# A change to a kernel

A Trainium2 kernel in Tile. Each change is traced through the code before it is run; then its result is given, and at the end why.

## The inputs

From the reference program:

~~~python
D_MODEL = 1024
BATCH = 1
SEQ = 256
DEPTH = 2
DEC_BATCH = 1
DEC_SEQ = 256
PAST_LEN = 128
N_META = 16
GRID_W = 64
BLOCK = 128
PAD = BLOCK - N_META
RET_HEADS = 4
RET_QK_DIM = 128
RET_V_DIM = 256
ATT_HEADS = 8
ATT_KV_HEADS = 2
ATT_HEAD_DIM = 128
D_FF = ((8 * D_MODEL + 3 * 256 - 1) // (3 * 256)) * 256
ROPE_BASE = 10000.0
NORM_EPS = 1e-6
RET_QK_W = RET_HEADS * RET_QK_DIM
RET_V_W = RET_HEADS * RET_V_DIM
ATT_Q_W = ATT_HEADS * ATT_HEAD_DIM
ATT_KV_W = ATT_KV_HEADS * ATT_HEAD_DIM
IN_SPLITS = (RET_QK_W, RET_QK_W, RET_V_W, RET_V_W, ATT_Q_W, ATT_KV_W, ATT_KV_W, D_MODEL, D_MODEL)
IN_WIDTH = RET_QK_W * 2 + RET_V_W * 2 + ATT_Q_W + ATT_KV_W * 2 + D_MODEL * 2
kernel_name = "hybrid_retention_gqa_encoder"
_drawn_inputs = setup_inputs
def setup_inputs(seed: int = 0) -> dict:
    key = jax.random.key(seed)
    ks = jax.random.split(key, 20)
    nrm = jax.random.normal
    base_decay = 5.0 + jnp.arange(RET_HEADS, dtype=jnp.float32)
    return {
        'x_prompt': nrm(ks[0], (BATCH, SEQ, D_MODEL), jnp.float32),
        'x_sample': nrm(ks[1], (DEC_BATCH, DEC_SEQ, D_MODEL), jnp.float32),
        'meta_tokens': nrm(ks[2], (N_META, D_MODEL), jnp.float32),
        'norm_mix': 1.0 + 0.02 * nrm(ks[3], (DEPTH, D_MODEL), jnp.float32),
        'w_in': nrm(ks[4], (DEPTH, D_MODEL, IN_WIDTH), jnp.float32) * D_MODEL ** -0.5,
        'ret_decay': base_decay[None, None, :] + 0.1 * nrm(ks[5], (DEPTH, 2, RET_HEADS), jnp.float32),
        'q_norm': 1.0 + 0.02 * nrm(ks[6], (DEPTH, ATT_HEAD_DIM), jnp.float32),
        'k_norm': 1.0 + 0.02 * nrm(ks[7], (DEPTH, ATT_HEAD_DIM), jnp.float32),
        'w_ret_o': nrm(ks[8], (DEPTH, RET_V_W, D_MODEL), jnp.float32) * RET_V_W ** -0.5,
        'w_att_o': nrm(ks[9], (DEPTH, ATT_Q_W, D_MODEL), jnp.float32) * ATT_Q_W ** -0.5,
        'w_out': nrm(ks[10], (DEPTH, D_MODEL, D_MODEL), jnp.float32) * D_MODEL ** -0.5,
        'norm_ffn': 1.0 + 0.02 * nrm(ks[11], (DEPTH, D_MODEL), jnp.float32),
        'w_ffn_in': nrm(ks[12], (DEPTH, D_MODEL, 2 * D_FF), jnp.float32) * D_MODEL ** -0.5,
        'w_ffn_out': nrm(ks[13], (DEPTH, D_FF, D_MODEL), jnp.float32) * D_FF ** -0.5,
        'norm_final': 1.0 + 0.02 * nrm(ks[14], (D_MODEL,), jnp.float32),
    }
def setup_inputs(seed=0):
    import zlib
    import numpy as np
    out = dict(_drawn_inputs(seed))
    spreads = {}
    factors = {'norm_mix': 2.756, 'q_norm': 8.0, 'k_norm': 8.0, 'norm_ffn': 2.759, 'norm_final': 2.874}
    for name, (base, spread) in spreads.items():
        noise = np.random.default_rng([zlib.crc32(name.encode()), seed]).standard_normal(out[name].shape)
        drawn = base * np.exp(spread * noise) if base else spread * noise
        out[name] = __import__('jax').numpy.asarray(drawn.astype(out[name].dtype))
    for name, factor in factors.items():
        out[name] = (out[name] * factor).astype(out[name].dtype)
    return out
~~~

## The kernel

This version passes the check below.

~~~python
import math
from contextlib import ExitStack
import numpy as np
import concourse.bass as bass
import concourse.tile as tile
from concourse import mybir
from concourse.masks import make_identity
F32 = mybir.dt.float32
F16 = mybir.dt.float16
I32 = mybir.dt.int32
F32R = mybir.dt.float32r
AF = mybir.ActivationFunctionType
ALU = mybir.AluOpType
AX = mybir.AxisListType
PSUM = bass.MemoryType.PSUM
DRAM = bass.MemoryType.DRAM
P = 128
D = 1024
KT = 8
S = 256
M = 16
N = S + M
DEPTH = 2
DFF = 2816
NF = DFF // P
EPS = 1e-6
QSC = 128.0 ** -0.5
GROUPS = ((0, 8), (8, 15), (15, 22))
DW = 16 + 128 + 272
BOTH, WARM, NSOLO = 2, 14, (4, 2)
NST, NK = 3, 4
NWK = ((8, 0, 5), (4, 2, 5))
NAO = ((2, 0, 2), (2, 2, 2), (2, 0, 2), (2, 2, 0))
NW, AHEAD, NTMP, NLIN = 4, 2, ((8, 0), (4, 4)), 3
DV, DS, DT, DO, DR, DN = 1, 3, 3, 2, 2, 1
FQ = (((2, 2), (2, 2), (2, 2), (1, 2), (1, 1), (1, 1), (1, 1), (1, 0)),
      ((4,), (4,), (4,), (4,), (4,), (2,), (2,), (2,)))
W_IN = {}
for _n, _c in (("rq", 4), ("rk", 4), ("rv", 8), ("rg", 8), ("aq", 8), ("ak", 2), ("av", 2), ("gr", 8), ("ga", 8)):
    W_IN[_n] = sum(c for _, c in W_IN.values())
    W_IN[_n] = (W_IN[_n], _c)
W_IN = {k: o for k, (o, _) in W_IN.items()}
NCST = (2 * DEPTH + 1) * KT + 2 * DEPTH + DEPTH * 8
KCH = ((16, 128, 0), (144, 128, 1))
def tables():
    f = np.float32
    lin = np.arange(64, dtype=f) * (f(1) / f(63))
    lin[-1] = 1
    ret_inv = np.power(10000.0, -lin.astype(np.float64)).astype(f)
    ax_inv = (10000.0 ** (-np.arange(32, dtype=np.float64) * 2.0 / 64)).astype(f)
    pos = np.arange(N, dtype=f)
    ra = (pos[:, None] * ret_inv[None, :]).astype(f)
    zeros = np.zeros(M, f)
    rows = np.concatenate([zeros, np.repeat(np.arange(S // 64, dtype=f), 64)])
    cols = np.concatenate([zeros, np.tile(np.arange(64, dtype=f), S // 64)])
    rowa = (rows[:, None] * ax_inv[None, :]).astype(f)
    cola = (cols[:, None] * ax_inv[None, :]).astype(f)
    def cs(a):
        a = a.astype(np.float64).T
        return np.cos(a).astype(f), np.sin(a).astype(f)
    c, s = cs(ra)
    tab = [np.concatenate([c, c]), np.concatenate([s, -s])]
    cr, sr = cs(rowa)
    cc, sc = cs(cola)
    tab += [np.concatenate([cr, cr, cc, cc]), np.concatenate([-sr, sr, -sc, sc])]
    rope = np.ascontiguousarray(np.stack(tab, axis=1))
    w = np.arange(DW, dtype=f)[None, :] - f(144) - np.arange(P, dtype=f)[:, None]
    rel = np.ascontiguousarray(np.stack([np.maximum(w, 0), np.maximum(-w, 0)], axis=1))
    return rope.astype(f), rel.astype(np.float16)
def hybrid_kernel(tc, ctx, a, y_dram):
    nc = tc.nc
    V, A, T, G = nc.vector, nc.scalar, nc.tensor, nc.gpsimd
    const = ctx.enter_context(tc.tile_pool(name="const", bufs=1))
    act = ctx.enter_context(tc.tile_pool(name="act", bufs=1))
    wts = ctx.enter_context(tc.tile_pool(name="wts", bufs=1))
    rows = ctx.enter_context(tc.tile_pool(name="rows", bufs=1))
    sml = ctx.enter_context(tc.tile_pool(name="sml", bufs=24))
    psl = ctx.enter_context(tc.tile_pool(name="psl", bufs=NLIN, space=PSUM))
    pss = ctx.enter_context(tc.tile_pool(name="pss", bufs=1, space=PSUM))
    psa = ctx.enter_context(tc.tile_pool(name="psa", bufs=6 - NLIN, space=PSUM))
    dpool = ctx.enter_context(tc.tile_pool(name="dpool", bufs=1, space=DRAM))
    def f32(t):
        return t.bitcast(F32)
    def lin(name="lin"):
        return psl.tile([P, 512], F32, tag="lin", name=name)
    def att(name="att"):
        return psa.tile([P, 512], F32, tag="att", name=name)
    def tmpt(name):
        return E["tmp"].tile([P, N], F32, tag="t", name=name, bufs=E["nt"][0])
    def small(name, w=1):
        return sml.tile([P, w], F32, tag="s", name=name)
    def grid(tag, dtype, pool=act, n=KT):
        t = pool.tile([P, n, 2, N], dtype, tag=tag, name=tag)
        return [t[:, :, 0], t[:, :, 1], t[:, :, :, M:]]
    def at(g, s, j, c0):
        return g[s][:, j] if s == BOTH else g[s][:, j, c0:]
    def of(ps, s, c0):
        return ps.rearrange("p (s n) -> p s n", s=2) if s == BOTH else ps[:, c0:N]
    def scratch(name, s, c0):
        if s == BOTH:
            return E["tmp"].tile([P, 2, S], F32, tag="t2", name=name, bufs=E["nt"][1])
        return tmpt(name)[:, c0:]
    def tab(i, s, c0, q=slice(None)):
        if s == BOTH:
            t = rope[q, i, M:].unsqueeze(1)
            return t.to_broadcast([t.shape[0], 2, S])
        return rope[q, i, c0:]
    E = {"h": grid("f", F32)}
    def open_tmp(l):
        if l:
            E["ct"].close()
        E["ct"], E["nt"] = ExitStack(), NTMP[l]
        E["tmp"] = E["ct"].enter_context(tc.tile_pool(name=f"tmp{l}", bufs=1))
    open_tmp(0)
    cst = const.tile([P, NCST], F32, name="cst")
    rope = const.tile([P, 4, N], F32, name="rope")
    nc.gpsimd.dma_start(cst, a["cst"])
    ident = const.tile([P, P], F32, name="ident")
    ones = const.tile([P, P], F32, name="ones")
    V.memset(ones, 1.0)
    make_identity(nc, ident)
    lnscb = const.tile([P, 1], F32, name="lnscb")
    V.memset(lnscb, math.log(QSC))
    ng = (2 * DEPTH + 1) * KT
    gains = cst[:, :ng].rearrange("p (g k) -> p g k", k=KT)
    qkg = cst[:, ng:ng + 2 * DEPTH]
    dec = cst[:, ng + 2 * DEPTH:]
    v80s = [const.tile([80, P], F32R, name=f"v80_{i}") for i in range(5)]
    p80s = [const.tile([80, N], F32R, name=f"p80_{i}") for i in range(2)]
    pm80s = [const.tile([80, 64], F32R, name=f"pm80_{i}") for i in range(2)]
    for t in v80s + p80s + pm80s:
        G.memset(f32(t), 0.0)
    turn = {"v": 0, "p": 0, "m": 0}
    def nxt(kind, ring):
        turn[kind] += 1
        return ring[(turn[kind] - 1) % len(ring)]
    lg = const.tile([P, DEPTH * 8], F32, name="lg")
    def decays():
        A.activation(lg, dec, AF.Exp, scale=-math.log(2.0))
        V.tensor_scalar(lg, lg, -1.0, 1.0, ALU.mult, ALU.add)
        A.activation(lg, lg, AF.Ln)
    def unit_ap(key):
        l, kind, j = key
        if kind == "ao":
            return a["w_att_o"][l, j], KT
        if kind == "ro":
            return a["w_ret_o"][l, j], KT
        if kind == "wo":
            return a["w_out"][l, j], KT
        if kind == "fa":
            return a["w_ffn_in"][l, j], KT
        if kind == "fu":
            return a["w_ffn_in"][l, NF + j], KT
        if kind[:2] == "fo":
            f0, f1 = GROUPS[int(kind[2:])]
            return a["w_ffn_out"][l, j][:, f0:f1], f1 - f0
        return a["w_in"][l, W_IN[kind] + j], KT
    wq, wready = [], {}
    def prefetch(n):
        while len(wready) < min(n, len(wq)):
            key = wq[len(wready)]
            ap, kt = unit_ap(key)
            wh = wts.tile([P, KT, P], F32R, tag="wh", name="wh", bufs=NW)
            wl = wts.tile([P, KT, P], F32R, tag="wl", name="wl", bufs=NW)
            for k in range(0, kt, NK):
                n = min(NK, kt - k)
                st = wts.tile([P, NK, P], F32, tag="st", name="wst", bufs=NST)
                nc.sync.dma_start(st[:, :n], ap[:, k:k + n])
                A.copy(wh[:, k:k + n], st[:, :n])
                V.tensor_tensor(wl[:, k:k + n], st[:, :n], f32(wh)[:, k:k + n], ALU.subtract)
            wready[key] = (wh, wl, kt)
    def mm(ps, key, hi, lo, s, c0):
        prefetch(wq.index(key) + 1 + AHEAD)
        wh, wl, kt = wready[key]
        out = of(ps, s, c0)
        for k in range(kt):
            T.matmul(out, wh[:, k], at(hi, s, k, c0), start=(k == 0), stop=False)
            T.matmul(out, wh[:, k], at(lo, s, k, c0), start=False, stop=False)
            T.matmul(out, wl[:, k], at(hi, s, k, c0), start=False, stop=(k == kt - 1))
    def split(dst_hi, dst_lo, src):
        A.copy(dst_hi, src)
        V.tensor_tensor(dst_lo, src, f32(dst_hi), ALU.subtract)
    def tanh(out, ps):
        A.activation(out, ps, AF.Tanh, scale=0.5)
    def mean_eps(x, ss, n):
        V.tensor_scalar(x, ss, 1.0 / n, EPS, ALU.mult, ALU.add)
    def rsqrt(ss, n, c=1.0, rows=P):
        x = small("rx", ss.shape[1])[:rows]
        mean_eps(x, ss, n)
        return newton(x, c)
    def newton(x, c):
        rows, m = x.shape
        r, w = (small(nm, m)[:rows] for nm in ("rr", "rw"))
        f = 0.375 * c
        V.tensor_scalar(r.bitcast(I32), x.bitcast(I32), -0.5, float(0x5F3759DF), ALU.mult, ALU.add)
        V.tensor_tensor(w, r, r, ALU.mult)
        V.scalar_tensor_tensor(w, w, -0.5 * f, x, ALU.mult, ALU.mult)
        V.scalar_tensor_tensor(r, w, 1.5 * f, r, ALU.add, ALU.mult)
        V.tensor_tensor(w, r, r, ALU.mult)
        V.scalar_tensor_tensor(w, w, 1.0 / (f * f), x, ALU.mult, ALU.mult)
        V.scalar_tensor_tensor(w, w, -10.0 / 3, w, ALU.add, ALU.mult)
        V.scalar_tensor_tensor(r, w, 5.0, r, ALU.add, ALU.mult)
        return r
    def colsum(sqs, c0, n, c=1.0, out=None):
        ps = att("css")
        for j, sq in enumerate(sqs):
            T.matmul(ps[:, c0:N], ones, sq, start=(j == 0), stop=(j == len(sqs) - 1))
        r = rows.tile([P, N], F32, tag="r", name="r", bufs=2) if out is None else out
        b = rows.tile([P, S + 32], F32, tag="rb", name="rb")
        nb = 8
        V.transpose(b[:, :S], ps[:, M:N])
        if c0 == 0:
            nb = 9
            V.transpose(b[:, S:], ps[:, :32])
        y = rsqrt(b[:, :nb * 32].rearrange("p (b j) -> p b j", j=32)[:, :, 0], n, c)
        if c0 == 0:
            V.transpose(r[:, :32], y[:, 8:9].to_broadcast([P, 32]))
        V.transpose(r[:, M:], y[:, :8].unsqueeze(2).to_broadcast([P, 8, 32]))
        return r
    acc = {}
    def norm_add(s, ht, c0, j):
        sq = scratch("sq", s, c0)
        A.activation(sq, ht, AF.Square)
        if j == 0:
            if s != 1:
                acc["t"] = rows.tile([P, 2, N], F32, tag="acc", name="acc")[:, :, c0:]
            if s != BOTH:
                acc[s] = [acc["t"][:, s]]
            else:
                acc[0], acc[1], acc[BOTH] = [acc["t"][:, 0]], [acc["t"][:, 1]], [acc["t"]]
            V.tensor_copy(acc[s][0], sq)
        elif j == KT - 1:
            acc[s].append(sq)
        else:
            V.tensor_tensor(acc[s][0], acc[s][0], sq, ALU.add)
    def norm_apply(s, gi, c0):
        r = colsum(acc.pop(s), c0, D)
        for k in range(KT):
            later(k // 2 if s else 0, norm_split, s, gi, c0, r, k)
        due(slot[0])
    def norm_split(s, gi, c0, r, k):
        t = tmpt("xn")[:, c0:]
        V.scalar_tensor_tensor(t, E["h"][s][:, k, c0:], gains[:, gi, k:k + 1], r[:, c0:], ALU.mult, ALU.mult)
        split(E["xh"][s][:, k, c0:], E["xl"][s][:, k, c0:], t)
    prog, steps, slot = [], [], [0]
    def later(d, f, *args):
        steps.append((slot[0] + d, f, args))
    def due(upto):
        while True:
            i = next((i for i, x in enumerate(steps) if x[0] <= upto), None)
            if i is None:
                return
            _, f, args = steps.pop(i)
            f(*args)
    def flush(kinds):
        while True:
            i = next((i for i, x in enumerate(steps) if x[1] in kinds), None)
            if i is None:
                return
            _, f, args = steps.pop(i)
            f(*args)
    def L(key, s, post):
        prog.append((key, s, post))
    def do(f, *args):
        prog.append((None, f, args))
    def layer(l):
        first = l == 0
        q0 = 0 if first else M
        st = {}
        def m0(s, c0=0):
            return M if first and s else c0
        def open_mixer():
            E["xh"], E["xl"] = grid("xh", F32R), grid("xl", F32R)
        def open_att():
            E["nqk"], E["nqk2"], E["nv"] = NWK[l]
            if not first:
                E["c1"].close()
                open_tmp(l)
            if not first:
                E["oh"], E["ol"] = grid("oh", F32R), grid("ol", F32R)
            E["sg"] = grid("f", F32)
            E["cm"], E["c1"] = ExitStack(), ExitStack()
            mpp = E["cm"].enter_context(tc.tile_pool(name=f"mp{l}", bufs=1))
            E["mp"] = grid("mp", F32, pool=mpp)
            E["wk"] = E["c1"].enter_context(tc.tile_pool(name=f"wka{l}", bufs=1))
            E["rel"] = E["wk"].tile([P, 2, DW], F16, name="rel")
            nc.sync.dma_start(E["rel"], a["rel"])
        def qkt(name):
            return E["wk"].tile([P, 2, N], F32R, tag="qk", name=name, bufs=E["nqk"])
        def qkt2(name):
            return E["wk"].tile([P, 2, 2, S], F32R, tag="qk2", name=name, bufs=E["nqk2"])
        def rope_ret(p, s, c0):
            t, u = scratch("rt", s, c0), scratch("ru", s, c0)
            V.tensor_tensor(t, p, tab(0, s, c0), ALU.mult)
            for a0, b0 in ((0, 64), (64, 0)):
                V.tensor_tensor(u[a0:a0 + 64], p[b0:b0 + 64], tab(1, s, c0, slice(b0, b0 + 64)), ALU.mult)
            V.tensor_tensor(t, t, u, ALU.add)
            return t
        def rope_ax(p, gi, s, c0):
            t, u = scratch("at", s, c0), scratch("au", s, c0)
            for a0, b0 in ((0, 32), (32, 0), (64, 96), (96, 64)):
                A.mul(u[a0:a0 + 32], p[b0:b0 + 32], qkg[b0:b0 + 32, gi:gi + 1])
            V.scalar_tensor_tensor(t, p, qkg[:, gi:gi + 1], tab(2, s, c0), ALU.mult, ALU.mult)
            V.tensor_tensor(u, u, tab(3, s, c0), ALU.mult)
            V.tensor_tensor(t, t, u, ALU.add)
            return t
        def ret_qk(ps, kind, hr, s, c0):
            t = rope_ret(of(ps, s, c0), s, c0)
            if s == BOTH:
                q = qkt2(kind)
                split(q[:, 0], q[:, 1], t)
                for i in range(2):
                    st[kind, i] = q[:, :, i]
                    later(DR + 2 * i, ret_s, i, hr)
                return
            q = qkt(kind)
            split(q[:, 0, c0:], q[:, 1, c0:], t)
            if first:
                if s:
                    A.copy(q[:, :, :M], f32(st[kind, "meta"])[:, :, :M])
                else:
                    st[kind, "meta"] = q
            st[kind, s] = q
            if kind == "rq":
                later(DR, ret_s, s, hr)
        def val1(ps, key):
            vt = tmpt("vt")
            c0 = m0(key[2])
            A.copy(vt[:, c0:], ps[:, c0:N])
            st["vt", key] = vt
            later(DV, val2, key)
        def val2(key):
            vt = st.pop(("vt", key))
            pt = att("vps")
            for c, w, i in KCH:
                T.transpose(pt[:, i * P:(i + 1) * P], vt[:, c:c + w], ident)
            v = E["wk"].tile([P, 2, 2, P], F32R, tag="v", name="v", bufs=E["nv"])
            split(v[:, 0], v[:, 1], pt[:, :2 * P].rearrange("p (c d) -> p c d", c=2))
            if first and key[2]:
                v80 = st.pop(("v80", key[:2]))
            else:
                T.transpose(pt[:M, 2 * P:3 * P], vt[:, :M], ident)
                v80 = nxt("v", v80s)
                mp = pt[:M, 2 * P:3 * P]
                A.copy(v80[0:16], mp)
                A.copy(v80[64:80], mp)
                V.tensor_tensor(v80[32:48], mp, f32(v80)[0:16], ALU.subtract)
                st["v80", key[:2]] = v80
            st["v", key] = (v, v80)
            if key[0] == "r" and key[1] % 2:
                later(DV, ret_o1, key[2], key[1] // 2)
        def pv(ps, v, v80, pt, p80, c0, c1, o=0):
            n = 0
            for i in range(2):
                for vi, pi in ((0, 0), (0, 1), (1, 0)):
                    T.matmul(ps[:, c0:c1], v[:, vi, i], pt[:, pi, i, c0 - o:c1 - o], start=(n == 0), stop=False)
                    n += 1
            T.matmul(ps[:, c0:c1], v80, p80[:, c0:c1], start=False, stop=True)
        def qk_mm(out, lq, c, w, r, r0, r1):
            T.matmul(out, lq[:, 0, c:c + w], r[:, 0, r0:r1], start=True, stop=False)
            T.matmul(out, lq[:, 0, c:c + w], r[:, 1, r0:r1], start=False, stop=False)
            T.matmul(out, lq[:, 1, c:c + w], r[:, 0, r0:r1], start=False, stop=True)
        def att_k1(ps, g, s):
            c0 = m0(s)
            sq = tmpt("ksq")
            A.activation(sq[:, c0:], ps[:, c0:N], AF.Square)
            st["k", g, s] = (rope_ax(ps[:, c0:N], 2 * l + 1, s, c0), sq)
            later(1, att_k2, g, s)
        def att_k2(g, s):
            c0 = m0(s)
            t, sq = st["k", g, s]
            r = colsum([sq[:, c0:]], c0, P)
            V.tensor_tensor(t, t, r[:, c0:], ALU.mult)
            k = qkt("k")
            split(k[:, 0, c0:], k[:, 1, c0:], t)
            if first and s:
                A.copy(k[:, :, :M], f32(st["k", g, 0])[:, :, :M])
            st["k", g, s] = k
        def att_q1(ps, s, hq):
            g, j = divmod(hq, 4)
            sq = scratch("qsq", s, M)
            A.activation(sq, of(ps, s, M), AF.Square)
            if s == BOTH:
                p = of(ps, s, M)
                st["sq", 0], st["sq", 1] = sq[:, 0], sq[:, 1]
                t = rope_ax(p, 2 * l, s, M)
                q = qkt2("q")
                split(q[:, 0], q[:, 1], t)
                for i in range(2):
                    st["q", i, hq] = q[:, :, i]
            else:
                st["sq", s] = sq
                c0 = m0(s, q0)
                t = rope_ax(ps[:, c0:N], 2 * l, s, c0)
                q = qkt("q")
                split(q[:, 0, M:], q[:, 1, M:], t[:, M - c0:])
                if c0 == 0:
                    if j == 0:
                        E["qm", g] = E["wk"].tile([P, 2, 64], F32R, tag="qm", name="qm", bufs=2)
                        E["sqm", g] = E["wk"].tile([P, 64], F32, tag="sqm", name="sqm")
                    qm, sqm = E["qm", g], E["sqm", g]
                    A.activation(sqm[:, j * M:(j + 1) * M], ps[:, :M], AF.Square)
                    split(qm[:, 0, j * M:(j + 1) * M], qm[:, 1, j * M:(j + 1) * M], t[:, :M])
                st["q", s, hq] = q[:, :, M:]
            if s:
                later(1, att_q2, hq, (st["sq", 0], st["sq", 1]))
                for s_ in range(2):
                    later(DS + 3 * s_, att_s, s_, hq)
                    if first and j == 3:
                        later(DS + 3 * s_ + 1, meta_s, s_, g)
        def att_q2(hq, sqs):
            ss = att("qss")
            for s in range(2):
                for i in range(2):
                    o = 4 * s + 2 * i
                    T.matmul(ss[:, o:o + 1], sqs[s][:, i * P:(i + 1) * P], ones[:, :1], start=True, stop=True)
            r = rsqrt(ss[:, :8].rearrange("p (a b) -> p a b", b=2)[:, :, 0], P, QSC)
            for s in range(2):
                st["qr", s, hq] = r[:, 2 * s:2 * s + 2]
        def softmax(sc, m, rows, r):
            mx, nb, sm, rs = (small(nm, m)[:rows] for nm in ("mx", "nb", "sm", "rs"))
            V.tensor_reduce(mx, sc, AX.X, ALU.max)
            V.scalar_tensor_tensor(nb, mx, -1.0, r, ALU.mult, ALU.mult)
            ps = []
            for i in range(m):
                p = tmpt("p")
                A.activation(p[:rows], sc[:, i], AF.Exp, scale=r[:, i:i + 1], bias=nb[:, i:i + 1],
                             accum_out=sm[:, i:i + 1])
                ps.append(p)
            V.reciprocal(rs, sm)
            for i in range(m):
                V.tensor_scalar(ps[i][:rows], ps[i][:rows], rs[:, i:i + 1], None, ALU.mult)
            return ps
        def att_s(s, hq):
            q, r = st.pop(("q", s, hq)), st.pop(("qr", s, hq))
            sc = pss.tile([P, 2, 512], F32, tag="sc", name="sc")
            for i in range(2):
                qk_mm(sc[:, i, :N], q, i * P, P, st["k", hq // 4, s], 0, N)
            st["p", s, hq] = softmax(sc[:, :, :N], 2, P, r)
            later(DT, att_t, s, hq)
        def att_t(s, hq):
            ps = st.pop(("p", s, hq))
            pt = E["wk"].tile([P, 2, 2, N - q0], F32R, tag="pt", name="pt", bufs=2)
            p80 = nxt("p", p80s)
            tp = att("ptp")
            for c, w, i in KCH:
                for j in range(2):
                    o = i * S + j * P
                    T.transpose(tp[:, o:o + P], ps[j][:, c:c + w], ident)
            split(pt[:, 0, :, M - q0:], pt[:, 1, :, M - q0:], tp.rearrange("p (c q) -> p c q", c=2))
            tp = att("ptm")
            for j in range(2):
                T.transpose(tp[:M, j * P:(j + 1) * P], ps[j][:, :M], ident)
            A.copy(p80[0:16, M:], tp[:M, :S])
            A.copy(p80[32:48, M:], tp[:M, :S])
            V.tensor_tensor(p80[64:80, M:], tp[:M, :S], f32(p80)[0:16, M:], ALU.subtract)
            st["pt", s, hq] = (pt, p80)
            later(DO, att_o, s, hq)
        def att_o(s, hq):
            pt, p80 = st.pop(("pt", s, hq))
            po = att("po")
            pv(po, *st["v", ("a", hq // 4, s)], pt, p80, M, N, q0)
            split(E["oh"][s][:, hq, M:], E["ol"][s][:, hq, M:], po[:, M:N])
        def meta_s(s, g):
            if s == 0:
                ss = att("mss")
                T.matmul(ss[:64, 0:1], E["sqm", g], ones[:, :1], start=True, stop=True)
                st["mr", g] = rsqrt(ss[:64, 0:1], P, QSC, rows=64)
            r = st["mr", g]
            sc = pss.tile([P, 2, 512], F32, tag="sc", name="msc")[:64, :1, :N]
            qk_mm(sc[:, 0], E["qm", g], 0, 64, st["k", g, s], 0, N)
            st["mp", s, g] = softmax(sc, 1, 64, r)[0]
            later(DT, meta_t, s, g)
        def meta_t(s, g):
            p = st.pop(("mp", s, g))
            tp = att("mtp")
            for c, w, i in KCH:
                T.transpose(tp[:, i * 64:(i + 1) * 64], p[:64, c:c + w], ident[:64, :64])
            T.transpose(tp[:M, 128:192], p[:64, :M], ident[:64, :64])
            ptm = E["wk"].tile([P, 2, 2, 64], F32R, tag="ptm", name="ptm", bufs=1)
            split(ptm[:, 0], ptm[:, 1], tp[:, :P].rearrange("p (c d) -> p c d", c=2))
            p80 = nxt("m", pm80s)
            A.copy(p80[0:16], tp[:M, 128:192])
            A.copy(p80[32:48], tp[:M, 128:192])
            V.tensor_tensor(p80[64:80], tp[:M, 128:192], f32(p80)[0:16], ALU.subtract)
            st["mpt", s, g] = (ptm, p80)
            later(DO, meta_o, s, g)
        def meta_o(s, g):
            ptm, p80 = st.pop(("mpt", s, g))
            po = att("mpo")
            pv(po, *st["v", ("a", g, s)], ptm, p80, 0, 64)
            for j in range(4):
                split(E["oh"][s][:, 4 * g + j, :M], E["ol"][s][:, 4 * g + j, :M], po[:, j * M:(j + 1) * M])
        def fin_rg(ps, s, j):
            c0 = m0(s, q0)
            p, t, u = of(ps, s, c0), scratch("gt", s, c0), at(E["sg"], s, j, c0)
            tanh(t, p)
            V.scalar_tensor_tensor(u, t, 1.0, p, ALU.add, ALU.mult)
            if first and s and j == KT - 1:
                G.tensor_copy(E["sg"][1][:, :, :M], E["sg"][0][:, :, :M])
        def fin_ga(ps, s, j):
            c0 = m0(s, q0)
            p = of(ps, s, c0)
            if ("r", s) in st:
                t = tmpt("gs")[:, c0:]
                V.tensor_tensor(t, p, st["r", s][:, c0:], ALU.mult)
                p = t
            tanh(at(E["mp"], s, j, c0), p)
            if first and s and j == KT - 1:
                G.tensor_copy(E["mp"][1][:, :, :M], E["mp"][0][:, :, :M])
        def fin_ao(ps, s, j):
            m = at(E["mp"], s, j, q0)
            V.scalar_tensor_tensor(m, m, 1.0, of(ps, s, q0), ALU.add, ALU.mult)
        def ret_d(hr):
            rel = E["rel"]
            dm = E["wk"].tile([P, DW], F32, tag="dm", name="dm")
            V.tensor_scalar(dm, rel[:, 1], lg[:, l * 8 + 4 + hr:l * 8 + 5 + hr], None, ALU.mult)
            V.scalar_tensor_tensor(dm, rel[:, 0], lg[:, l * 8 + hr:l * 8 + 1 + hr], dm, ALU.mult, ALU.add)
            A.activation(dm, dm, AF.Exp, bias=lnscb)
            st["dm", hr] = dm
        def ret_s(s, hr):
            q, k, dm = st.pop(("rq", s)), st.pop(("rk", s)), st["dm", hr]
            pt = E["wk"].tile([P, 2, 2, N - q0], F32R, tag="pt", name="rpt", bufs=2)
            p80 = nxt("p", p80s)
            for c, w, i in KCH:
                sc = att("rsc")
                qk_mm(sc[:, q0:N], k, c, w, q, 0, N - q0)
                t = tmpt("rs")
                b0 = 144 - c
                V.tensor_tensor(t[:, q0:], sc[:, q0:N], dm[:, b0 + q0:b0 + N], ALU.mult)
                split(pt[:, 0, i], pt[:, 1, i], t[:, q0:])
            sc = att("rsm")
            qk_mm(sc[:M, q0:N], k, 0, M, q, 0, N - q0)
            t = tmpt("rsmt")
            V.tensor_tensor(t[:M, q0:], sc[:M, q0:N], dm[:M, 144 + q0:144 + N], ALU.mult)
            A.copy(p80[0:16, q0:], t[:M, q0:])
            A.copy(p80[32:48, q0:], t[:M, q0:])
            V.tensor_tensor(p80[64:80, q0:], t[:M, q0:], f32(p80)[0:16, q0:], ALU.subtract)
            st["rpt", s] = (pt, p80)
        def ret_o1(s, hr):
            pt, p80 = st.pop(("rpt", s))
            sqs = []
            for i in range(2):
                po = att("rpo")
                pv(po, *st.pop(("v", ("r", 2 * hr + i, s))), pt, p80, q0, N, q0)
                g = E["sg"][s][:, 2 * hr + i, q0:]
                sqs.append(tmpt("rsq")[:, q0:])
                A.activation(sqs[i], po[:, q0:N], AF.Square)
                V.tensor_tensor(g, g, po[:, q0:N], ALU.mult)
            V.tensor_tensor(sqs[0], sqs[0], sqs[1], ALU.add)
            later(DN, ret_o2, s, hr, sqs[0])
        def ret_o2(s, hr, sq):
            r = colsum([sq], q0, 2 * P, 0.5)
            for i in range(2):
                g = E["sg"][s][:, 2 * hr + i, q0:]
                V.tensor_tensor(g, g, r[:, q0:], ALU.mult)
            if hr == 3:
                retg(s, hr)
        def open_o():
            E["oh"], E["ol"] = grid("oh", F32R), grid("ol", F32R)
        def retg(s, hr):
            j = 2 * hr
            split(E["oh"][s][:, j:j + 2, q0:], E["ol"][s][:, j:j + 2, q0:], E["sg"][s][:, j:j + 2, q0:])
        def close_ret():
            E["c1"].close()
            E["c1"] = E["cm"].enter_context(ExitStack())
            wk = E["c1"].enter_context(tc.tile_pool(name=f"wkm{l}", bufs=1))
            E["mh"], E["ml"] = grid("mh", F32R, pool=wk), grid("ml", F32R, pool=wk)
        def load_h():
            E["h"] = grid("f", F32)
            for s in range(2):
                if first:
                    nc.gpsimd.dma_start(E["h"][s], a["x"][s])
                else:
                    nc.gpsimd.dma_start(E["h"][s][:, :, M:], E["hd"][s])
        def fin_gr(ps, s, j):
            c0 = m0(s, q0)
            t = scratch("th", s, 0 if first else M)
            st["th", s, j] = t
            tanh(t if s == BOTH else t[:, c0 - N:], of(ps, s, c0))
            if first and s:
                G.tensor_copy(t[:, :M], st["th", 0, j][:, :M])
        def fin_ro(ps, s, j):
            t = st["th", s, j]
            V.scalar_tensor_tensor(t, t, 1.0, of(ps, s, q0), ALU.add, ALU.mult)
            V.tensor_tensor(t, t, at(E["mp"], s, j, q0), ALU.add)
            split(at(E["mh"], s, j, q0), at(E["ml"], s, j, q0), t)
        def fin_wo(ps, s, j):
            hh = at(E["h"], s, j, q0)
            V.scalar_tensor_tensor(hh, of(ps, s, q0), 0.5, hh, ALU.mult, ALU.add)
            norm_add(s, hh, q0, j)
            if j == KT - 1:
                if s == 0:
                    later(1, open_ffn)
                later(1, norm_apply, s, DEPTH + l, q0)
        def open_ffn():
            E["cm"].close()
            E["c1"] = ExitStack()
            E["wk"] = E["c1"].enter_context(tc.tile_pool(name=f"wkf{l}", bufs=1))
            E["xh"], E["xl"] = grid("xh", F32R), grid("xl", F32R)
        def open_group(gi):
            n = GROUPS[gi][1] - GROUPS[gi][0]
            pool, tg = ((act, "o"), (E["wk"], "g"))[gi % 2]
            E["g", gi] = grid(tg + "h", F32R, pool=pool, n=n), grid(tg + "l", F32R, pool=pool, n=n)
        def fin_fa(ps, s, f):
            st["fa", s, f] = ps
        def fin_fu(pu, s, f):
            gi = next(i for i, (f0, f1) in enumerate(GROUPS) if f0 <= f < f1)
            i = f - GROUPS[gi][0]
            pa = of(st.pop(("fa", s, f)), s, q0)
            t = scratch("ft", s, q0)
            tanh(t, pa)
            V.scalar_tensor_tensor(t, t, 1.0, pa, ALU.add, ALU.mult)
            V.tensor_tensor(t, t, of(pu, s, q0), ALU.mult)
            gh, gl = E["g", gi]
            split(at(gh, s, i, q0), at(gl, s, i, q0), t)
        def fin_fo(ps, s, j, last):
            hh = at(E["h"], s, j, q0)
            V.scalar_tensor_tensor(hh, of(ps, s, q0), 0.5, hh, ALU.mult, ALU.add)
            if last:
                norm_add(s, hh, q0, j)
            if last and j == KT - 1:
                if l == DEPTH - 1:
                    later(1, final, s)
                else:
                    if s == 0:
                        E["hd"] = dpool.tile([2, P, KT, S], F32, name="hd")
                        later(1, open_mixer)
                    nc.gpsimd.dma_start(E["hd"][s], E["h"][s][:, :, M:])
                    later(1, norm_apply, s, l + 1, 0)
                    if s == 1:
                        later(1, layers[l + 1])
        X = lambda: (E["xh"], E["xl"])
        O = lambda: (E["oh"], E["ol"])
        MM = lambda: (E["mh"], E["ml"])
        def U(kind, j, s, rhs, c0, post, *args, bank=lin):
            L((l, kind, j), s, (rhs, c0, post, args, bank))
        pair = (0, 1) if first else (BOTH,)
        fillers = []
        for kind, rhs, post in (("rg", X, fin_rg), ("ga", X, fin_ga), ("ao", O, fin_ao)):
            for j in range(KT):
                if kind == "ga" and j < NSOLO[l]:
                    continue
                for s in pair:
                    fillers.append((kind, j, s, rhs, q0 if kind == "ao" else m0(s, q0), post, s, j))
        def F(n):
            while n > 0 and fillers:
                f = fillers.pop(0)
                U(*f)
                n -= len(pair) % 2 + 1
        def open_first():
            open_mixer()
            E["uh"], E["ul"] = grid("oh", F32R), grid("ol", F32R)
            st["rt"] = rows.tile([P, 2, N], F32, tag="acc", name="r0")
        def x_split(s):
            c0, prev = m0(s), None
            for k in range(KT):
                h, g = E["h"][s][:, k, c0:], gains[:, l, k:k + 1]
                A.mul(E["uh"][s][:, k, c0:], h, g)
                V.scalar_tensor_tensor(E["ul"][s][:, k, c0:], h, g, f32(E["uh"][s])[:, k, c0:],
                                       ALU.mult, ALU.subtract)
        def x_scale(s):
            c0 = m0(s)
            sqs = []
            for k in range(KT):
                sq = tmpt("xsq")[:, c0:]
                A.activation(sq, E["h"][s][:, k, c0:], AF.Square)
                sqs.append(sq)
            st["r", s] = colsum(sqs, c0, D, out=st["rt"][:, s])
        def close_first():
            for s in range(2):
                del st["r", s]
            E["oh"], E["ol"] = grid("oh", F32R), grid("ol", F32R)
        layers[l] = open_att
        def KV(g):
            for s in range(2):
                U("ak", g, s, X, m0(s), att_k1, g, s)
            for s in range(2):
                U("av", g, s, X, m0(s), val1, ("a", g, s))
        def Q(hq):
            for s in pair:
                U("aq", hq, s, X, m0(s, q0), att_q1, s, hq)
                F(FQ[l][hq][s % 2])
        UX = lambda: (E["uh"], E["ul"])
        if first:
            do(open_first)
            do(x_split, 0)
            do(open_att)
            for s in range(2):
                for j in range(NSOLO[0]):
                    U("ga", j, s, UX, m0(s), lambda ps, *args: later(1, fin_ga, ps, *args), s, j)
                    if j == 0:
                        do(x_scale, s)
                        for k in range(KT):
                            do(lambda s=s, k=k: later(1 + k // 2, norm_split, s, l, m0(s), st["r", s], k))
                        if s == 0:
                            do(x_split, 1)
            do(later, 1, close_first)
            do(later, 8, decays)
            KV(0)
        else:
            for s in range(2):
                U("ak", 0, s, X, 0, att_k1, 0, s)
                U("ga", 0, s, X, q0, fin_ga, s, 0)
                U("av", 0, s, X, 0, val1, ("a", 0, s))
                U("ga", 1, s, X, q0, fin_ga, s, 1)
        for hq in range(8):
            if hq == 3:
                KV(1)
            Q(hq)
        while fillers and fillers[0][0] != "ao":
            F(1)
        do(ret_d, 0)
        def rv(j):
            for s in range(2):
                U("rv", j, s, X, m0(s), val1, ("r", j, s))
        for hr in range(4):
            for s in range(2):
                U("rk", hr, s, X, m0(s), ret_qk, "rk", hr, s, m0(s))
            if hr == 0:
                rv(0)
                do(flush, (att_s, att_t, att_o, meta_s, meta_t, meta_o))
            for s in pair:
                U("rq", hr, s, X, m0(s, q0), ret_qk, "rq", hr, s, m0(s, q0))
            F(NAO[hr][0])
            if hr < 3:
                do(ret_d, hr + 1)
            if hr:
                rv(2 * hr)
                F(NAO[hr][1])
                if hr == 3:
                    do(open_o)
                    for h in range(3):
                        for s in range(2):
                            do(later, 2 * h + s, retg, s, h)
            rv(2 * hr + 1)
            F(NAO[hr][2])
        for i in range(0, KT, 2):
            for s in pair:
                for j in (i, i + 1):
                    U("gr", j, s, X, m0(s, q0), fin_gr, s, j)
            if i == 0:
                do(due, 1 << 30)
                do(close_ret)
                do(load_h)
            for s in pair:
                for j in (i, i + 1):
                    U("ro", j, s, O, q0, fin_ro, s, j)
        def out(kind, rhs, post, *args):
            for js, ss in (((0, 1), pair), ((2, 3), pair), ((4, 5, 6, 7), range(2))):
                for s in ss:
                    for j in js:
                        U(kind, j, s, rhs, q0, post, s, j, *args)
        out("wo", MM, fin_wo)
        for gi, (f0, f1) in enumerate(GROUPS):
            do(open_group, gi)
            fs = list(range(f0, f1))
            blocks = [(fs[:2], range(2))] + [([f], pair) for f in fs[2:]] if gi == 0 else [([f], pair) for f in fs]
            for b, ss in blocks:
                for s in ss:
                    for f in b:
                        U("fa", f, s, X, q0, fin_fa, s, f)
                        U("fu", f, s, X, q0, fin_fu, s, f, bank=att)
            out(f"fo{gi}", (lambda gi: lambda: E["g", gi])(gi), fin_fo, gi == 2)
    def final(s):
        r = colsum(acc.pop(s), M, D)
        for k in range(0, KT, 2):
            later(k // 2 if s == 0 else 0, final_out, s, k, r)
    def final_out(s, k, r):
        for i in (k, k + 1):
            y = E["h"][s][:, i, M:]
            V.scalar_tensor_tensor(y, y, gains[:, 2 * DEPTH, i:i + 1], r[:, M:], ALU.mult, ALU.mult)
        q = nc.sync if k % 4 else nc.scalar
        q.dma_start(y_dram[s, :, k:k + 2], E["h"][s][:, k:k + 2, M:])
    layers = {}
    for l in range(DEPTH):
        layer(l)
    do(due, 1 << 30)
    do(lambda: (E["c1"].close(), E["ct"].close()))
    for op in prog:
        if op[0] is not None and op[0] not in wq:
            wq.append(op[0])
    ps = att("warm")
    for i in range(WARM):
        T.matmul(ps[:, :P], ones, ones, start=True, stop=True)
    prefetch(1)
    for k in range(0, KT, 2):
        nc.sync.dma_start(E["h"][0][:, k:k + 2], a["x"][0, :, k:k + 2])
    prefetch(2)
    nc.sync.dma_start(rope, a["rope"])
    for k in range(0, KT, 4):
        nc.sync.dma_start(E["h"][1][:, k:k + 4], a["x"][1, :, k:k + 4])
    for key, f, rest in prog:
        if key is None:
            f(*rest)
        else:
            rhs, c0, post, args, bank = rest
            hi, lo = rhs()
            ps = bank(key[1])
            mm(ps, key, hi, lo, f, c0)
            slot[0] += 2 if f == BOTH else 1
            post(ps, *args)
            due(slot[0])
    due(1 << 30)
def kernel(**inputs):
    import concourse.bacc as bacc
    from concourse.bass_utils import run_bass_kernel_spmd
    v = {k: np.asarray(x) for k, x in inputs.items()}
    def units(w):
        l, k, n = w.shape
        return np.ascontiguousarray(w.reshape(l, k // P, P, n // P, P).transpose(0, 3, 2, 1, 4))
    def cols(g):
        return g.reshape(-1, KT, P).transpose(2, 0, 1)
    rope, rel = tables()
    x = np.stack([np.concatenate([v["meta_tokens"], v[n][0]]) for n in ("x_prompt", "x_sample")])
    host = {
        "x": x.reshape(2, N, KT, P).transpose(0, 3, 2, 1),
        "cst": np.concatenate([
            np.concatenate([cols(v["norm_mix"]), cols(v["norm_ffn"]), cols(v["norm_final"])], axis=1).reshape(P, -1),
            np.stack([v["q_norm"], v["k_norm"]], axis=1).reshape(2 * DEPTH, P).T,
            np.broadcast_to(v["ret_decay"].reshape(1, DEPTH * 8), (P, DEPTH * 8))], axis=1),
        "rope": rope,
        "rel": rel,
    }
    for name in ("w_in", "w_ret_o", "w_att_o", "w_out", "w_ffn_in", "w_ffn_out"):
        host[name] = units(v[name])
    nc = bacc.Bacc("TRN2", target_bir_lowering=False, num_devices=1)
    arrays, aps = {}, {}
    for name, arr in host.items():
        arrays["in_" + name] = np.ascontiguousarray(arr)
        aps[name] = nc.dram_tensor("in_" + name, arr.shape, mybir.dt.from_np(arr.dtype), kind="ExternalInput").ap()
    y_dram = nc.dram_tensor("out_y", (2, P, KT, S), F32, kind="ExternalOutput").ap()
    with tile.TileContext(nc) as tc, ExitStack() as ctx:
        hybrid_kernel(tc, ctx, aps, y_dram)
    r = run_bass_kernel_spmd(nc, [arrays], core_ids=[0])
    y = r.results[0]["out_y"].transpose(0, 3, 2, 1).reshape(2, S, D)
    return np.ascontiguousarray(y[0:1]), np.ascontiguousarray(y[1:2])
~~~

## The check

Each version is built for the chip and then run in the instruction-level simulator with its race detector on. The run must end, and the outputs must be finite and agree with the reference within bounds. A version can fail by a data race, a semaphore race, a deadlock, NaN or inf, wrong values, a read of memory that it has not written, or a refusal by the build. The simulator fills memory that was never written with NaN and refuses most reads of bytes that still belong to an earlier tile. Tile gives a tile its slot at its first write; tiles of one tag take their slots in the order in which the code first writes them, while other ready work may be reordered; a deadlock over slots is found when the kernel is built.

## Change 1, to the kernel above

~~~diff
--- before.py
+++ after.py
@@ -27,7 +27,7 @@
 QSC = 128.0 ** -0.5
 GROUPS = ((0, 8), (8, 15), (15, 22))
 DW = 16 + 128 + 272
-BOTH, WARM, NSOLO = 2, 14, (4, 2)
+BOTH, WARM, NSOLO = 2, 14, 4
 NST, NK = 3, 4
 NWK = ((8, 0, 5), (4, 2, 5))
 NAO = ((2, 0, 2), (2, 2, 2), (2, 0, 2), (2, 2, 0))
@@ -233,14 +233,22 @@
             acc[s].append(sq)
         else:
             V.tensor_tensor(acc[s][0], acc[s][0], sq, ALU.add)
-    def norm_apply(s, gi, c0):
-        r = colsum(acc.pop(s), c0, D)
-        for k in range(KT):
-            later(k // 2 if s else 0, norm_split, s, gi, c0, r, k)
-        due(slot[0])
-    def norm_split(s, gi, c0, r, k):
+    def u_split(s, k, gi, c0):
+        h, uh, g = at(E["h"], s, k, c0), at(E["uh"], s, k, c0), gains[:, gi, k:k + 1]
+        A.mul(uh, h, g)
+        V.scalar_tensor_tensor(at(E["ul"], s, k, c0), h, g, f32(uh), ALU.mult, ALU.subtract)
+    def norm_scale(s, sqs, c0):
+        if s == 0:
+            rt = rows.tile([P, 2, N], F32, tag="rn", name="rn")
+            E["r"] = [rt[:, 0], rt[:, 1], rt[:, :, M:]]
+        colsum(sqs, c0, D, out=E["r"][s])
+    def scale(s, c0):
+        return E["r"][s] if s == BOTH else E["r"][s][:, c0:]
+    def open_u(tag):
+        E["uh"], E["ul"] = grid(tag + "h", F32R), grid(tag + "l", F32R)
+    def norm_split(s, gi, c0, k):
         t = tmpt("xn")[:, c0:]
-        V.scalar_tensor_tensor(t, E["h"][s][:, k, c0:], gains[:, gi, k:k + 1], r[:, c0:], ALU.mult, ALU.mult)
+        V.scalar_tensor_tensor(t, E["h"][s][:, k, c0:], gains[:, gi, k:k + 1], E["r"][s][:, c0:], ALU.mult, ALU.mult)
         split(E["xh"][s][:, k, c0:], E["xl"][s][:, k, c0:], t)
     prog, steps, slot = [], [], [0]
     def later(d, f, *args):
@@ -269,15 +277,13 @@
         st = {}
         def m0(s, c0=0):
             return M if first and s else c0
-        def open_mixer():
-            E["xh"], E["xl"] = grid("xh", F32R), grid("xl", F32R)
+        tx, to = (("x", "o"), ("o", "x"))[l]
         def open_att():
             E["nqk"], E["nqk2"], E["nv"] = NWK[l]
             if not first:
                 E["c1"].close()
                 open_tmp(l)
-            if not first:
-                E["oh"], E["ol"] = grid("oh", F32R), grid("ol", F32R)
+            E["xh"], E["xl"] = grid(tx + "h", F32R), grid(tx + "l", F32R)
             E["sg"] = grid("f", F32)
             E["cm"], E["c1"] = ExitStack(), ExitStack()
             mpp = E["cm"].enter_context(tc.tile_pool(name=f"mp{l}", bufs=1))
@@ -501,9 +507,9 @@
         def fin_ga(ps, s, j):
             c0 = m0(s, q0)
             p = of(ps, s, c0)
-            if ("r", s) in st:
+            if E["scaled"]:
                 t = tmpt("gs")[:, c0:]
-                V.tensor_tensor(t, p, st["r", s][:, c0:], ALU.mult)
+                V.tensor_tensor(t, p, E["r"][s][:, c0:], ALU.mult)
                 p = t
             tanh(at(E["mp"], s, j, c0), p)
             if first and s and j == KT - 1:
@@ -557,7 +563,7 @@
             if hr == 3:
                 retg(s, hr)
         def open_o():
-            E["oh"], E["ol"] = grid("oh", F32R), grid("ol", F32R)
+            E["oh"], E["ol"] = grid(to + "h", F32R), grid(to + "l", F32R)
         def retg(s, hr):
             j = 2 * hr
             split(E["oh"][s][:, j:j + 2, q0:], E["ol"][s][:, j:j + 2, q0:], E["sg"][s][:, j:j + 2, q0:])
@@ -588,48 +594,47 @@
         def fin_wo(ps, s, j):
             hh = at(E["h"], s, j, q0)
             V.scalar_tensor_tensor(hh, of(ps, s, q0), 0.5, hh, ALU.mult, ALU.add)
+            u_split(s, j, DEPTH + l, q0)
             norm_add(s, hh, q0, j)
             if j == KT - 1:
-                if s == 0:
-                    later(1, open_ffn)
-                later(1, norm_apply, s, DEPTH + l, q0)
+                later(1, norm_scale, s, acc.pop(s), q0)
         def open_ffn():
             E["cm"].close()
             E["c1"] = ExitStack()
             E["wk"] = E["c1"].enter_context(tc.tile_pool(name=f"wkf{l}", bufs=1))
-            E["xh"], E["xl"] = grid("xh", F32R), grid("xl", F32R)
         def open_group(gi):
             n = GROUPS[gi][1] - GROUPS[gi][0]
             pool, tg = ((act, "o"), (E["wk"], "g"))[gi % 2]
             E["g", gi] = grid(tg + "h", F32R, pool=pool, n=n), grid(tg + "l", F32R, pool=pool, n=n)
         def fin_fa(ps, s, f):
-            st["fa", s, f] = ps
+            st["fa", s, f] = t = scratch("fa", s, q0)
+            V.tensor_tensor(t, of(ps, s, q0), scale(s, q0), ALU.mult)
         def fin_fu(pu, s, f):
             gi = next(i for i, (f0, f1) in enumerate(GROUPS) if f0 <= f < f1)
             i = f - GROUPS[gi][0]
-            pa = of(st.pop(("fa", s, f)), s, q0)
-            t = scratch("ft", s, q0)
-            tanh(t, pa)
-            V.scalar_tensor_tensor(t, t, 1.0, pa, ALU.add, ALU.mult)
+            ta, t = st.pop(("fa", s, f)), scratch("ft", s, q0)
+            tanh(t, ta)
+            V.scalar_tensor_tensor(t, t, 1.0, ta, ALU.add, ALU.mult)
+            V.tensor_tensor(t, t, scale(s, q0), ALU.mult)
             V.tensor_tensor(t, t, of(pu, s, q0), ALU.mult)
             gh, gl = E["g", gi]
             split(at(gh, s, i, q0), at(gl, s, i, q0), t)
         def fin_fo(ps, s, j, last):
             hh = at(E["h"], s, j, q0)
             V.scalar_tensor_tensor(hh, of(ps, s, q0), 0.5, hh, ALU.mult, ALU.add)
-            if last:
-                norm_add(s, hh, q0, j)
-            if last and j == KT - 1:
+            if not last:
+                return
+            if l < DEPTH - 1:
+                u_split(s, j, l + 1, q0)
+            norm_add(s, hh, q0, j)
+            if j == KT - 1:
                 if l == DEPTH - 1:
                     later(1, final, s)
-                else:
-                    if s == 0:
-                        E["hd"] = dpool.tile([2, P, KT, S], F32, name="hd")
-                        later(1, open_mixer)
-                    nc.gpsimd.dma_start(E["hd"][s], E["h"][s][:, :, M:])
-                    later(1, norm_apply, s, l + 1, 0)
-                    if s == 1:
-                        later(1, layers[l + 1])
+                    return
+                if s == 0:
+                    E["hd"] = dpool.tile([2, P, KT, S], F32, name="hd")
+                nc.gpsimd.dma_start(E["hd"][s], E["h"][s][:, :, M:])
+                later(1, norm_scale, s, acc.pop(s), q0)
         X = lambda: (E["xh"], E["xl"])
         O = lambda: (E["oh"], E["ol"])
         MM = lambda: (E["mh"], E["ml"])
@@ -639,7 +644,7 @@
         fillers = []
         for kind, rhs, post in (("rg", X, fin_rg), ("ga", X, fin_ga), ("ao", O, fin_ao)):
             for j in range(KT):
-                if kind == "ga" and j < NSOLO[l]:
+                if kind == "ga" and j < NSOLO:
                     continue
                 for s in pair:
                     fillers.append((kind, j, s, rhs, q0 if kind == "ao" else m0(s, q0), post, s, j))
@@ -649,16 +654,8 @@
                 U(*f)
                 n -= len(pair) % 2 + 1
         def open_first():
-            open_mixer()
-            E["uh"], E["ul"] = grid("oh", F32R), grid("ol", F32R)
-            st["rt"] = rows.tile([P, 2, N], F32, tag="acc", name="r0")
-        def x_split(s):
-            c0, prev = m0(s), None
-            for k in range(KT):
-                h, g = E["h"][s][:, k, c0:], gains[:, l, k:k + 1]
-                A.mul(E["uh"][s][:, k, c0:], h, g)
-                V.scalar_tensor_tensor(E["ul"][s][:, k, c0:], h, g, f32(E["uh"][s])[:, k, c0:],
-                                       ALU.mult, ALU.subtract)
+            E["scaled"] = True
+            open_att()
         def x_scale(s):
             c0 = m0(s)
             sqs = []
@@ -666,12 +663,10 @@
                 sq = tmpt("xsq")[:, c0:]
                 A.activation(sq, E["h"][s][:, k, c0:], AF.Square)
                 sqs.append(sq)
-            st["r", s] = colsum(sqs, c0, D, out=st["rt"][:, s])
+            norm_scale(s, sqs, c0)
         def close_first():
-            for s in range(2):
-                del st["r", s]
-            E["oh"], E["ol"] = grid("oh", F32R), grid("ol", F32R)
-        layers[l] = open_att
+            E["scaled"] = False
+            open_o()
         def KV(g):
             for s in range(2):
                 U("ak", g, s, X, m0(s), att_k1, g, s)
@@ -683,27 +678,25 @@
                 F(FQ[l][hq][s % 2])
         UX = lambda: (E["uh"], E["ul"])
         if first:
-            do(open_first)
-            do(x_split, 0)
-            do(open_att)
-            for s in range(2):
-                for j in range(NSOLO[0]):
-                    U("ga", j, s, UX, m0(s), lambda ps, *args: later(1, fin_ga, ps, *args), s, j)
-                    if j == 0:
-                        do(x_scale, s)
+            do(open_u, to)
+            for k in range(KT):
+                do(u_split, 0, k, l, 0)
+        do(open_first)
+        for s in range(2):
+            for j in range(NSOLO):
+                U("ga", j, s, UX, m0(s, q0), lambda ps, *args: later(first, fin_ga, ps, *args), s, j)
+                if first and j == 0:
+                    do(x_scale, s)
+                    if s == 0:
                         for k in range(KT):
-                            do(lambda s=s, k=k: later(1 + k // 2, norm_split, s, l, m0(s), st["r", s], k))
-                        if s == 0:
-                            do(x_split, 1)
-            do(later, 1, close_first)
+                            do(u_split, 1, k, l, M)
+                if j == s:
+                    for k in range(KT):
+                        do(later, 1 + k // 2, norm_split, s, l, m0(s), k)
+        do(later, 1, close_first)
+        if first:
             do(later, 8, decays)
-            KV(0)
-        else:
-            for s in range(2):
-                U("ak", 0, s, X, 0, att_k1, 0, s)
-                U("ga", 0, s, X, q0, fin_ga, s, 0)
-                U("av", 0, s, X, 0, val1, ("a", 0, s))
-                U("ga", 1, s, X, q0, fin_ga, s, 1)
+        KV(0)
         for hq in range(8):
             if hq == 3:
                 KV(1)
@@ -751,7 +744,9 @@
                 for s in ss:
                     for j in js:
                         U(kind, j, s, rhs, q0, post, s, j, *args)
+        do(open_u, "x")
         out("wo", MM, fin_wo)
+        do(open_ffn)
         for gi, (f0, f1) in enumerate(GROUPS):
             do(open_group, gi)
             fs = list(range(f0, f1))
@@ -759,8 +754,10 @@
             for b, ss in blocks:
                 for s in ss:
                     for f in b:
-                        U("fa", f, s, X, q0, fin_fa, s, f)
-                        U("fu", f, s, X, q0, fin_fu, s, f, bank=att)
+                        U("fa", f, s, UX, q0, fin_fa, s, f)
+                        U("fu", f, s, UX, q0, fin_fu, s, f, bank=att)
+            if gi == 2:
+                do(open_u, "x")
             out(f"fo{gi}", (lambda gi: lambda: E["g", gi])(gi), fin_fo, gi == 2)
     def final(s):
         r = colsum(acc.pop(s), M, D)
@@ -772,7 +769,6 @@
             V.scalar_tensor_tensor(y, y, gains[:, 2 * DEPTH, i:i + 1], r[:, M:], ALU.mult, ALU.mult)
         q = nc.sync if k % 4 else nc.scalar
         q.dma_start(y_dram[s, :, k:k + 2], E["h"][s][:, k:k + 2, M:])
-    layers = {}
     for l in range(DEPTH):
         layer(l)
     do(due, 1 << 30)
~~~

### Trace

1. The hunks, in the order of the diff.
 - `NSOLO` becomes 4 for both layers. This sets the count of leading `ga` units and the skip in `fillers`.
 - `norm_apply` goes. `u_split`, `norm_scale`, `scale` and `open_u` come, with a new `rows` tag `rn` of shape [P, 2, N] F32. `norm_split` now reads `E["r"]`.
 - `open_att` now creates `xh`/`xl` on tags `tx`, which is "x" in layer 0 and "o" in layer 1. `open_o` uses `to`.
 - `fin_ga` tests `E["scaled"]`.
 - `fin_wo` and `fin_fo` call `u_split` and queue `norm_scale`. `open_ffn` becomes a direct step.
 - `fin_fa` evacuates to a `t`/`t2` scratch tile. `fin_fu` uses it and multiplies by `scale` again.
 - `open_first`, `x_scale` and `close_first` are rewritten, and `layers` goes.
 - The layer prologue runs for both layers, with `norm_split` queued at `j == s`.
 - `open_u("x")` comes before `wo` and before the last `fo`. FFN units read `UX`.

2. Arithmetic of the rescaled path. `uh + ul` equals h·gain, and the row scale is applied after the matmul. `fin_fa` gives ta = a·r. `fin_fu` gives (tanh(ta/2)+1)·ta·r·u, which is the same product as before. `fin_ga` multiplies by `E["r"][s][:, c0:]`. The values agree.

3. Who writes `E["r"]`? `colsum(..., out=E["r"][s])` writes `r[:, M:]` always and `r[:, :32]` when c0 == 0. In layer 0, `x_scale(1)` has c0 = 16, so `rt[:, 1, :16]` stays unwritten; `fin_ga` and `norm_split` for s = 1 read from 16 on. After `wo` of layer 0, c0 = 0 for both s and all 272 columns are written. In layer 1, c0 = 16, and `scale(BOTH, ...)` is `rt[:, :, M:]`. The first FFN block begins with f0, f1 at s = 0, so `norm_scale(1)`, queued one slot ahead, runs after the first unit and before s = 1 is read. This closes.

4. `acc.pop(s)` is evaluated at j = 7 right after `acc[s].append(sq)`, so the list holds two operands. With BOTH, `acc[0]` and `acc[1]` are views of one tile, and j = 4..7 run per s. This closes.

5. Space. The new tag `rn` adds 2·272·4 = 2176 bytes per partition to `rows`, which stays open throughout. The tag `acc`, which layer 0 used for the scale before, is still allocated by `norm_add`. No tag is dropped: `r` keeps bufs=2 for `att_k2` and `ret_o2`. The total is needed in bytes.
 - const: cst 256, rope 4352, ident 512, ones 512, lnscb 32, v80 2560, p80 2176, pm80 512, lg 64; sum 10976.
 - act: f, xh, xl, oh, ol, each 8·2·272·4 = 17408; sum 87040.
 - wts: wh 16384, wl 16384, st 3·2048 = 6144; sum 38912.
 - rows: r 2176, rb 1152, acc 2176, rn 2176; sum 7680.
 - sml: 24 slots, largest 9 words, padded to 64; 1536 (864 unpadded).
 - layer 0 mixer: tmp 8·1088 = 8704, mp 17408. The wka pool holds rel 1664, qk 17408, v 10240, qm 1024, sqm 256, pt 8704, ptm 1024, dm 1664, in all 41984.
 - Layer 0 total: 10976+87040+38912+7680+1536+8704+17408+41984 = 214240.
 - layer 1 mixer: tmp 4·1088+4·2048 = 12544, mp 17408. The wka pool holds rel 1664, qk 8704, qk2 8192, v 10240, pt 8192, dm 1664, in all 38656.
 - Layer 1 total: 214752.

6. The limit. The Trainium skill's SBUF page gives 224 KiB active less 16 KiB of DMA scratch, about 208 KiB or 212992 bytes. Without `rn` the sums are 212064 and 212576, under it by 928 and 416, each less than one more `t` slot. With `rn` they exceed it by 1248 and 1760. With `sml` and the small constants unpadded (716 bytes less) they still exceed it, by 532 and 1044. The "≈" leaves some doubt, but the earlier totals lying just under the figure support it. Not closed: the build should find no space.

7. Lifetime of `sq` at the layer change. At j = 7, s = 1 of `fo2`, `later(1, norm_scale, s, acc.pop(s), q0)` keeps `sq` from pool `tmp0`. The next program entry is layer 1's `do(open_first)`, whose `open_att` calls `open_tmp(1)` and thus `E["ct"].close()`. `norm_scale(1)` runs only after the first `ga` unit, so `colsum` reads a tile of a closed pool. The replaced code queued `norm_apply` ahead of `layers[l + 1]`. Whether the builder refuses this is not shown.

8. Are the splits done before `ak` reads them? For s = 1 they are queued after `ga` j = 1, at slot t, with delay `1 + k // 2`; k = 6 and 7 fall at t+4. The units after it are `ga` j = 2 (t+1), `ga` j = 3 (t+2), `ak` s = 0 (t+3) and `ak` s = 1 (t+4). In the main loop `mm(...)` comes before `slot[0] += ...` and `due(slot[0])`. So `ak` s = 1 emits its matmuls on `xh[1][:, 6]` and `xh[1][:, 7]` before their `norm_split` is emitted. For s = 0, queued at j = 0, the last split falls at the first s = 1 unit, which is early enough. The passing code queued s = 1 at j = 0 as well, and its t+4 was `ak` s = 0, one unit earlier. In layer 0 tag `xh` has no prior tile, so this is a read of never-written bytes. It is certain if the kernel runs.

9. Other places. `u_split(1, k, l, M)` precedes the `ga` units of s = 1, so UX is written there. `do(open_u, "x")` before `wo` takes the tag of layer 0's `xh`, whose last readers are the q/k/v/gate units, all earlier. In layer 1, "x" held `oh`, read by `ro` and also done. The `u` of layer 1 lives on "x" while `xh` goes to "o", last used by group 2. `fin_fa`'s scratch lives across one unit: one of eight `t` slots or one of four `t2`. `A.mul` into F32R and the `f32(uh)` view are forms already used by `x_split`. These close.

10. Ranking. Step 6 is met at the build, before any instruction runs: the new `rn` tag takes the mixer phases of both layers past 208 KiB. Step 7 could also be refused there. If the build accepted the kernel, step 8 would make it read unwritten `xh` bytes in layer 0. The forecast is a refusal for space, with the unwritten read as the fallback.

Verdict before the run: the build refuses it (chance of passing: 4 in 100).

### Result

The version was refused by the build.

~~~text
ValueError: Not enough space for pool "wka0" with 41 kb per partition, max_allocated=0 in MemoryType.SB. There was 39.625 kb per partition left
  Pool allocated at kernel.py:291
  line 829, in kernel: with tile.TileContext(nc) as tc, ExitStack() as ctx:
~~~

## Trying a fix

Steps 5 and 6 found it: `wka0` needs 41 KiB, its 41984 bytes, and finds 39.625 KiB, 40576. The missing 1408 come from the added 2176-byte `rn`; layer 1 misses 1920. `acc` is spent once `colsum` has summed it, so its tile can carry the scale.

~~~diff
--- before.py
+++ after.py
@@ -35,5 +35,5 @@
 DV, DS, DT, DO, DR, DN = 1, 3, 3, 2, 2, 1
 FQ = (((2, 2), (2, 2), (2, 2), (1, 2), (1, 1), (1, 1), (1, 1), (1, 0)),
-      ((4,), (4,), (4,), (4,), (4,), (2,), (2,), (2,)))
+      ((4,), (4,), (4,), (4,), (2,), (2,), (2,), (2,)))
 W_IN = {}
 for _n, _c in (("rq", 4), ("rk", 4), ("rv", 8), ("rg", 8), ("aq", 8), ("ak", 2), ("av", 2), ("gr", 8), ("ga", 8)):
@@ -224,5 +224,6 @@
         if j == 0:
             if s != 1:
-                acc["t"] = rows.tile([P, 2, N], F32, tag="acc", name="acc")[:, :, c0:]
+                E["rt"] = rows.tile([P, 2, N], F32, tag="acc", name="acc")
+                acc["t"] = E["rt"][:, :, c0:]
             if s != BOTH:
                 acc[s] = [acc["t"][:, s]]
@@ -240,5 +241,5 @@
     def norm_scale(s, sqs, c0):
         if s == 0:
-            rt = rows.tile([P, 2, N], F32, tag="rn", name="rn")
+            rt = E["rt"]
             E["r"] = [rt[:, 0], rt[:, 1], rt[:, :, M:]]
         colsum(sqs, c0, D, out=E["r"][s])
@@ -635,5 +636,5 @@
                     E["hd"] = dpool.tile([2, P, KT, S], F32, name="hd")
                 nc.gpsimd.dma_start(E["hd"][s], E["h"][s][:, :, M:])
-                later(1, norm_scale, s, acc.pop(s), q0)
+                later(1 - s, norm_scale, s, acc.pop(s), q0)
         X = lambda: (E["xh"], E["xl"])
         O = lambda: (E["oh"], E["ol"])
@@ -656,4 +657,6 @@
         def open_first():
             E["scaled"] = True
+            if first:
+                E["rt"] = rows.tile([P, 2, N], F32, tag="acc", name="r0")
             open_att()
         def x_scale(s):
@@ -691,5 +694,5 @@
                         for k in range(KT):
                             do(u_split, 1, k, l, M)
-                if j == s:
+                if j == 0:
                     for k in range(KT):
                         do(later, 1 + k // 2, norm_split, s, l, m0(s), k)
~~~

Without `rn`, `wka0` has 768 bytes spare and `wka1` 256. No scale is read between the next `acc` tile's first write and its `norm_scale`. Three hidden faults are mended: `norm_scale(1)` runs before `tmp0` closes (step 7), splits precede `ak` (step 8), and layer 1's `FQ` asks for 12 fillers, not 13, whose last would be an `ao` ahead of the heads. Slot deadlock in the changed schedule remains the main risk. Chance of passing: 77 in 100.

The patched version passed the check.

The run confirms that the patched version builds and that its values agree; it was not run on a chip. The patch cures the shortage, but no hunk was tested alone. "Three hidden faults" is too many: the starting kernel passes with `att_k2` reading `tmp0` tiles after `open_att` closes that pool. Thus `later(1 - s, …)` adds an order that the closing of the pool did not require. Setting layer 1's last `FQ` entry to `(0,)` would also give 12.

## Why change 1 failed

A pool has to fit in what the pools open beside it leave; that rule comes from the message, the sizes from the code. Before the change layer 0's scale lay in a tile of tag `acc`, named `r0`, and the later `r` tiles reused the two slots of their own tag, so `rows` needed no further tag. The patch restores that sharing, extends it to every scale that `norm_scale` writes, and takes no slot from `NWK`.

On a chip. The build refuses this version, so no program exists and nothing reaches a chip.

The trace in hindsight. Steps 5 and 6 decided it, and step 5's `wka` sum matches the message exactly.

Step 6 is off by 160 bytes in "they exceed it by 1248 and 1760": the message gives 1408 for layer 0, and the same base gives 1920 for layer 1. Likewise "by 928 and 416" becomes 768 and 256. The 160 bytes between are not explained by printed lines; 208 KiB is marked "≈" in the Trainium skill's SBUF page.

Step 8's second fault follows from the code (not run). The patched version lacks it: with `if j == 0:` the last s = 1 splits are emitted after `ak` s = 0 and before `ak` s = 1 reads them.

The trace missed a third fault, which also follows from the code (not run). Step 1 notes that `NSOLO` changes the skip in `fillers`, but no step recounts them. Layer 1 now has 8 `rg` and 4 `ga` fillers, 12 in all, while its `FQ` row took 2·5 + 3 = 13. The thirteenth, emitted after `aq` 7, is `ao` j = 0, which reads all eight heads of `oh` before `att_o` has written the last ones. The patched row takes 2·4 + 4 = 12.

Step 9's "one of eight `t` slots" holds for layer 0 only: the first FFN block of layer 1 runs per s with four `t` slots. Its conclusion stands, since the patched version has the same ring.

Step 7's order is gone from the patched version, so its run says nothing of it. The starting kernel answers the doubt: it reads `tmp0` tiles in `att_k2` after closing the pool, and it passes.

To carry over. When a change adds bytes to a pool, by a tag, a buffer or a larger tile, add up the pools open at the same time in each phase of the kernel, in bytes, and compare with the free space. When deferred work is queued later, count the slots again up to its first reader.
